# A change to a kernel

A Trainium2 kernel in raw Bass. Each change is traced through the code before it is run; then its result is given, and at the end why.

## The inputs

From the reference program:

~~~python
D_MODEL = 1024
BATCH = 1
SEQ = 512
DEPTH = 1
GRID_W = 64
CTX_LEN = 256
DN_HEADS = 4
DN_DK = 128
DN_DV = 128
DN_QK = DN_HEADS * DN_DK
DN_WIDTH = DN_HEADS * DN_DV
DN_CONV_DIM = 2 * DN_QK + DN_WIDTH
SHORT_CONV = 7
CHUNK = 64
CF_CH = 512
CF_K = 31
D_MIX = DN_WIDTH + CF_CH
OFF_Z = DN_CONV_DIM
OFF_BA = OFF_Z + DN_WIDTH
OFF_CF = OFF_BA + 4 * DN_HEADS
D_IN = OFF_CF + 2 * CF_CH
N_EXPERTS = 64
TOP_K = 6
N_GROUPS = 8
TOPK_GROUPS = 4
D_EXPERT = 256
D_SHARED = 256
ROUTED_SCALE = 2.5
MOE_BLOCK = 128
EPS = 1e-6
DEPTH_2 = 2
HEAD_DIM = 64
D_MIX_2 = D_MODEL
N_GH = 4
GROUP_W = N_GH * HEAD_DIM
IDX_HEADS = 8
IDX_DIM = 64
TOPK_MAX = 256
RET_THETA = 10000.0
GLA_DK = HEAD_DIM // 2
GLA_RANK = 16
GLA_TAU = 16.0
DIFF_DK = HEAD_DIM // 2
ROPE_THETA = 500000.0
ROPE_FRAC = 4
D_FF = 4 * D_MODEL
Q_BLOCK = 128
NEG_INF = -1e30
IN_COLS = sum(IN_SPLITS)
_drawn_inputs = setup_inputs
def setup_inputs(seed=0):
    out = dict(first_inputs(seed))
    for name, value in second_inputs(seed + 1).items():
        if name != "x":
            out[name + "_2"] = value
    return out
def setup_inputs(seed=0):
    import zlib
    import numpy as np
    out = dict(_drawn_inputs(seed))
    spreads = {}
    factors = {'c_ctx': 3.892,
     'dn_norm_g': 2.672,
     'cf_ln_g': 2.974,
     'cf_ln_b': 3.465,
     'attn_pre_g_2': 2.794,
     'attn_post_g_2': 5.723,
     'mlp_pre_g_2': 5.631,
     'mlp_post_g_2': 5.83,
     'gla_ba_2': 5.307,
     'lam_q1_2': 5.341,
     'lam_k1_2': 4.022,
     'lam_q2_2': 8.0,
     'lam_k2_2': 6.051,
     'head_norm_g_2': 5.362}
    for name, (base, spread) in spreads.items():
        noise = np.random.default_rng([zlib.crc32(name.encode()), seed]).standard_normal(out[name].shape)
        drawn = base * np.exp(spread * noise) if base else spread * noise
        out[name] = jnp.asarray(drawn.astype(out[name].dtype))
    for name, factor in factors.items():
        out[name] = (out[name] * factor).astype(out[name].dtype)
    return out
~~~

## The kernel

This version passes the check below. Parts that the changes do not touch are left out, as marked.

~~~python
from contextlib import ExitStack
import math
import numpy as np
import concourse.bass as bass
from concourse import mybir
F32 = mybir.dt.float32
I32 = mybir.dt.int32
U32 = mybir.dt.uint32
ACT = mybir.ActivationFunctionType
ALU = mybir.AluOpType
AX = mybir.AxisListType
P = 128
# ... lines 13 to 282 left out
        before = [max([m for m in range(n) if slot_of[m] == slot_of[n]], default=None) for n in range(len(tiles))]
# ... lines 284 to 1266 left out
        def _(pe):
            cond_pe()
            pe_.wait_ge(silu.sem, 1)
            pe_.wait_ge(ps_zero.sem, 1)
            mod_tile_pe(MOD_SCALE[0])
            norm_pe()
            mod_tile_pe(MOD_SCALE[1])
            mod_turn_pe(MOD_SCALE)
            proj_pe()
            glu_pe(cg_mm, None)
            l2_pe()
            glu_pe(ca_mm, cf_ev)
            ba_pe()
            turn_kv_pe()
            ba_turn_pe()
            z_pe()
            delta_pe()
            heads_pe()
        @block.scalar
        def _(act):
            loads_act(act)
            squares_x_act((0, 1))
            cond_act()
            squares_x_act((2, 3))
            norm_c_act()
            mod_act(MOD_SCALE[:1])
            turned_act()
            mod_act(MOD_SCALE[1:])
            scaled_act()
            mod_act(MOD_SHIFT)
            shift_act()
            proj_act()
            squares_act()
            glu_act()
            l2_act()
            ba_act()
            turned_kv_act()
            ba_rows_act()
            z_act((0,))
            gates_act()
            z_act((1,))
            gates_out_act()
            z_act((2, 3))
            delta_act()
            heads_act()
            later.wait_stored(act)
        @block.vector
        def _(dve):
            cond_dve()
            squares_c_dve()
            norm_x_dve()
            turned_dve()
            scale_dve()
            scaled_dve()
            conv_zero_dve()
            shift_dve()
            proj_dve()
            l2_dve()
            for cch in range(2):
                cf_product_dve(cch)
                cf_conv_dve(cch)
            cf_product_dve(2)
            cf_product_dve(3)
            cf_conv_dve(2)
            gates_in_dve()
            cf_conv_dve(3)
            gates_dve()
            gates_out_dve()
            key_gates_dve()
            delta_dve()
            heads_dve()
NE, GROUPS, KEEP, TOP6 = 64, 8, 4, 6
DE = 256
ROUTED = 2.5
N_BIG, LOOPED, UNROLL, N_EARLY = 16, 2, 2, 3
EMPTY = 65536
N_PAIR = (NE - N_BIG) // 2
N_OVER = 32
N_HUGE = 2
N_STATIC = N_PAIR + N_BIG + N_HUGE - LOOPED
# ... lines 1347 to 1352 stand in the diff
BK_GLOWER, BK_ELOWER, BK_STEPS = BK_IOTA + P, BK_IOTA + P + 64, BK_IOTA + P + 128
BK_EARLY, BK_FIRST, BK_DEST = BK_STEPS + 4, BK_STEPS + 4 + NE, BK_STEPS + 5 + NE
BK_COLS = BK_DEST + NT * TOP6
CI_PAIR, CI_BIG = 4, 4 + 2 * N_PAIR
CI_OVER = CI_BIG + N_BIG
def moe_constants():
    c = np.zeros((P, BK_COLS), np.float32)
    i = np.arange(P)
    c[:, BK_ID:BK_ID + P] = np.eye(P)
    c[:, BK_STRICT:BK_STRICT + P] = i[:, None] < i[None]
    c[:, BK_ONES:BK_ONES + P] = 1.0
    c[:, BK_TOK:BK_TOK + NT] = i[:, None] + P * np.arange(NT)[None]
    c[:, BK_IOTA:BK_IOTA + P] = i[None]
    g = np.arange(GROUPS)
    c[:, BK_GLOWER:BK_GLOWER + 64] = (g[None, :] < g[:, None]).reshape(-1)[None]
    c[:, BK_ELOWER:BK_ELOWER + NE] = np.arange(NE)[None] < i[:, None]
    c[:, BK_STEPS:BK_STEPS + 4] = P * np.arange(4)[None]
    first = np.maximum(N_EARLY - np.arange(NE), 0) * 1024.0
    c[0, BK_EARLY:BK_EARLY + NE] = first
    c[0:NE, BK_FIRST] = first
    for t in range(NT):
        c[:, BK_DEST + t * TOP6:BK_DEST + (t + 1) * TOP6] = (t * P + i[:, None]) * 8 + np.arange(TOP6)[None] - EMPTY
    return c
def moe(nc, X, mod, b_mod, g_ffn, router_w, router_bias, w_gate, w_up, w_down, s_gate, s_up, s_down,
        g_final, consts, XN, tile_src, tile_dst, tile_loaded, first_vectors, vectors_loaded, unit, first_rs):
    pe_, act_, dve_, pool_ = nc.tensor, nc.scalar, nc.vector, nc.gpsimd
    h_rows = nc.dram_tensor("h_rows", [T, D], F32).ap()
    y_rows = nc.dram_tensor("y_rows", [T * 8, D], F32).ap()
    with Scope(nc) as ctx:
        def sb(name, cols, parts=P, dt=F32):
            return ctx.enter_context(nc.sbuf_tensor(f"{name}_m", [parts, cols], dt))
        def sig(name):
            return Signal(ctx, nc, f"{name}_m")
        HT = sb("hT", KD * T)
        SH = sb("shared", NT * D)
        W = sb("w", 3 * 6144)
        GY = sb("rows_io", 2 * RING_IO * D)
        GA, YB = GY[:, 0:RING_IO * D], GY[:, RING_IO * D:2 * RING_IO * D]
        GT = sb("gatheredT", 2 * D)
        SAS = sb("shared_act", 2 * D)
        K = sb("consts", BK_COLS)
        VR, VC, MC = sb("vrows", P), sb("vcols", 64), sb("modcols", 16)
        S = sb("small", 64)
        SA, AT = sb("silu", 2 * DE), sb("aT", 2 * DE)
        RW = sb("router", KD * NE)
        RB = sb("rbias", NE)
        R = [sb(f"route{i}", NT * NE) for i in range(7)]
        R4 = sb("eights", NT * 64)
        SL = sb("slots", NT * 8)
        WK = sb("slotw", NT * 8)
        SLI, ADR = sb("sloti", NT * 8, dt=I32), sb("addr", NT * 8, dt=I32)
        TABF = sb("tablef", NBLK)
        TAB, DST = sb("table", NBLK + UNROLL, dt=I32), sb("dest", NBLK, dt=I32)
        IDX, IDY = sb("index", RING_IO, dt=I32), sb("indexy", RING_IO, dt=I32)
        CI = sb("passes", CI_OVER + N_OVER, dt=I32)
        CF = sb("passesf", 4 + N_OVER)
        CB = sb("ranks", 16)
        OR, M2 = sb("order", NE), sb("rank_rows", 3 * NE + N_OVER + 1)
        JK = sb("junk", 2 * NE)
        RS = sb("spread_rows", 3 * NE)
        GB = sb("gateb", D)
        GF = sb("gfinal", D)
        PS = ctx.enter_context(nc.psum_tensor("ps_m", [P, 8, 512], F32))
        x3 = X[:, :].rearrange("p (t d) -> p t d", t=NT)
        sh3 = SH[:, :].rearrange("p (t d) -> p t d", t=NT)
        xn = XN[:, :].rearrange("p (t d) -> p t d", t=NT)
        SQV = HT[:, 2 * D:4 * D]
        hT = HT[:, :].rearrange("p (k t) -> p k t", k=KD)
        rw = RW[:, :].rearrange("p (k e) -> p k e", k=KD)
        ident, strict, ones = K[:, BK_ID:BK_ID + P], K[:, BK_STRICT:BK_STRICT + P], K[:, BK_ONES:BK_ONES + P]
        ms, rs = S[:, 0:8], S[:, 8:12]
        minus_half = S[:, 40:44]
        own_v, own_a, own_g = sig("dve"), sig("act"), sig("pool")
        gu_cols = [W[:, r * 6144:r * 6144 + 4096] for r in range(3)] + [HT[:, :]]
        dn_cols = [W[:, r * 6144 + 4096:(r + 1) * 6144] for r in range(3)] + [XN[:, 0:2048]]
        gu_w = [c.rearrange("p (m k n) -> p k m n", k=KD, m=2) for c in gu_cols]
        dn_w = [c.rearrange("p (k n) -> p k n", k=2) for c in dn_cols]
        row_k = [GA[:, r * D:(r + 1) * D].rearrange("p (q k) -> p k q", k=KD) for r in range(RING_IO)]
        act_k = SA[:, DE:2 * DE].rearrange("p (q k) -> p k q", k=2)
        ld_const, ld_vec, ld_row, ld_rw, ld_sh, ld_shd = (sig(n) for n in ("ld_const", "ld_vec", "ld_row", "ld_rw", "ld_sh", "ld_shd"))
# ... lines 1433 to 1571 left out
        cnt, above_n, ties, rank, big, cap, base, tmp, extra, nob, upto, jump, before, huge, behind = [CB[0:NE, n:n + 1] for n in range(15)]
        order_p = PS[:, 6, 64:64 + NE]
        base_row, cap_row, jump_row = [RS[:, n * NE:(n + 1) * NE].rearrange("p (o e) -> p o e", o=1).to_broadcast([P, NT, NE]) for n in range(3)]
        def ranks_dve():
# ... lines 1576 to 1589 left out
            V.tensor_scalar(huge, rank, N_EARLY - 0.5, float(P), ALU.is_gt, ALU.mult).then_inc(own_v.sem, own_v.up())
            V.tensor_scalar(behind, rank, N_EARLY + N_HUGE - 0.5, float(P), ALU.is_gt, ALU.mult).then_inc(own_v.sem, own_v.up())
# ... lines 1592 to 1600 left out
            V.tensor_scalar(tmp, rank, 64.0, float(64 * N_BIG + N_PAIR * P), ALU.mult, ALU.add).then_inc(own_v.sem, own_v.up())
            V.tensor_scalar(huge, rank, N_EARLY + 0.5, float(P), ALU.is_gt, ALU.mult).then_inc(own_v.sem, own_v.up())
# ... lines 1603 to 1700 left out
                V.scalar_tensor_tensor(o, sel[:, t * NE:(t + 1) * NE], SL[:, t * 8 + k:t * 8 + k + 1], wd[:, t * NE:(t + 1) * NE],
                                       ALU.is_equal, ALU.mult, accum_out=WK[:, t * 8 + k:t * 8 + k + 1]).then_inc(own_v.sem, own_v.up())
            V.wait_ge(own_v.sem, own_v.n)
        hot_part = [XN[:, t * TOP6 * P:(t + 1) * TOP6 * P].rearrange("p (k n) -> p k n", k=TOP6) for t in range(NT)]
        hot_block = [[GT[:, (t * TOP6 + k) * NBLK:(t * TOP6 + k + 1) * NBLK] for k in range(TOP6)] for t in range(NT)]
        def counts_pe():
            pe_.wait_ge(ro_mask.sem, 1)
            early = K[:, BK_EARLY:BK_EARLY + NE]
            pe_.matmul(PS[:, 0, 0:NE], ones, early, start=True, stop=False)
            for j in range(NT):
                pe_.matmul(PS[:, 0, 0:NE], ones, mask[:, j * NE:(j + 1) * NE], start=False, stop=j == NT - 1)
            pe_.matmul(PS[0:NE, 0, NE:NE + 1], early, ones[:, 0:1], start=True, stop=False)
            for j in range(NT):
                mm = pe_.matmul(PS[0:NE, 0, NE:NE + 1], mask[:, j * NE:(j + 1) * NE], ones[:, 0:1], start=False, stop=j == NT - 1)
            mm.then_inc(ro_cnt.sem, ro_cnt.up())
            for t in range(NT):
                for j in range(t + 1):
                    mm = pe_.matmul(PS[:, 1, t * NE:(t + 1) * NE], strict if j == t else ones, mask[:, j * NE:(j + 1) * NE], start=j == 0, stop=j == t)
            mm.then_inc(ro_pos.sem, ro_pos.up())
        def ranks_pe():
            pe_.wait_ge(ro_rank.sem, 1)
            pe_.wait_ge(rturn.copied.sem, 2 * NT)
            pe_.matmul(order_p, ones[0:NE, :], OR[0:NE, :], start=True, stop=True).then_inc(ro_order.sem, ro_order.up())
            pe_.wait_ge(ro_nob.sem, 1)
            pe_.matmul(PS[0:NE, 6, 0:1], strict[0:NE, 0:NE], nob, start=True, stop=True).then_inc(ro_before.sem, ro_before.up())
            pe_.wait_ge(ro_rows.sem, 1)
            pe_.matmul(PS[:, 7, 0:3 * NE + N_OVER + 1], ones[0:NE, :], M2[0:NE, :], start=True, stop=True).then_inc(ro_spread.sem, ro_spread.up())
        def table_pe(t):
            pe_.wait_ge(ro_hot.sem, (t + 1) * (TOP6 + 1))
            for k in range(TOP6):
                mm = pe_.matmul(PS[:, 0, 0:NBLK], hot_part[t][:, k, :], hot_block[t][k], start=t == 0 and k == 0, stop=t == NT - 1 and k == TOP6 - 1)
            if t == NT - 1:
                mm.then_inc(ro_tab.sem, ro_tab.up())
        sg_mm, sg_silu, sg_a, sd_mm, sd_ev = (sig(n) for n in ("sg_mm", "sg_silu", "sg_a", "sd_mm", "sd_ev"))
        shw = SH[:, :].rearrange("p (m k n) -> p k m n", k=KD, m=2)
        shd = XN[:, 2048:4096].rearrange("p (k n) -> p k n", k=2)
        sa = SAS[:, 0:2 * 512].rearrange("p (c t) -> p c t", c=2)
        sa_sig = SAS[:, 1024:2048].rearrange("p (c t) -> p c t", c=2)
        def shared_pe(c, m, k0=0, k1=KD):
            pe_.wait_ge(ld_sh.sem, 16 * 2)
            for k in range(k0, k1):
                mm = pe_.matmul(PS[:, 2 + 2 * c + m, :], shw[:, k, m, c * P:(c + 1) * P], hT[:, k, :], start=k == 0, stop=k == KD - 1)
            if m == 1 and k1 == KD:
                mm.then_inc(sg_mm.sem, sg_mm.up())
        def shared_down_pe(n):
            t, half = n // 2, n % 2
            if n == 0:
                pe_.wait_ge(sg_a.sem, 2)
                pe_.wait_ge(ld_shd.sem, 16)
            if n >= 2:
                pe_.wait_ge(sd_ev.sem, n - 1)
            for c in range(2):
                mm = pe_.matmul(PS[:, 6 + n % 2, :], sa[:, c, t * P:(t + 1) * P], shd[:, c, half * 512:(half + 1) * 512], start=c == 0, stop=c == 1)
            mm.then_inc(sd_mm.sem, sd_mm.up())
        def shared_silu_act():
            for c in range(2):
                act_.wait_ge(sg_mm.sem, c + 1)
                act_.activation(sa_sig[:, c, :], PS[:, 2 + 2 * c, :], ACT.Silu).then_inc(sg_silu.sem, sg_silu.up())
        def shared_down_act(n):
            act_.wait_ge(sd_mm.sem, n + 1)
            act_.activation(SH[:, n * 512:(n + 1) * 512], PS[:, 6 + n % 2, :], ACT.Copy).then_inc(sd_ev.sem, sd_ev.up())
        def shared_dve(c):
            dve_.wait_ge(sg_silu.sem, c + 1)
            dve_.tensor_tensor(sa[:, c, :], sa_sig[:, c, :], PS[:, 3 + 2 * c, :], ALU.mult).then_inc(sg_a.sem, sg_a.up())
        ga_loaded = [sig(f"ga_loaded{r}") for r in range(RING_IO)]
        ix_set, iy_set = [sig(f"ix_set{r}") for r in range(RING_IO)], [sig(f"iy_set{r}") for r in range(RING_IO)]
        y_stored = [sig(f"y_stored{r}") for r in range(RING_IO)]
        x_mm, x_ev, gu_mm, gu_silu, gu_a, at_mm, at_ev, dn_mm, dn_done, dn_ev_a, dn_ev_v = (
            sig(n) for n in ("x_mm", "x_ev", "gu_mm", "gu_silu", "gu_a", "at_mm", "at_ev", "dn_mm", "dn_done", "dn_ev_a", "dn_ev_v"))
        padded, y_all = sig("padded"), sig("y_all")
        hg = [GT[:, i * D:(i + 1) * D].rearrange("p (k s) -> p k s", k=KD) for i in range(2)]
        block_of, experts_of, resident = [], [], []
        def single_passes(r):
            both = N_EARLY <= r < N_EARLY + N_HUGE
            first = N_PAIR + r + min(max(r - N_EARLY, 0), N_HUGE)
            for half in range(2 if both else 1):
                block_of.append(first + half)
                experts_of.append([CI_BIG + r])
                resident.append(half == 1)
        for n in range(N_EARLY):
# ... lines 1781 to 1788 stand in the diff
                block_of.append(pair)
                experts_of.append([CI_PAIR + 2 * pair, CI_PAIR + 2 * pair + 1])
                resident.append(False)
                pair += 1
        slots_of, loads, freed_by = [], [], []
        for s in range(N_STATIC):
            if resident[s]:
                slots_of.append(slots_of[-1])
                freed_by[-1] = s
                continue
            slots_of.append([(len(loads) + n) % W_SLOTS for n in range(len(experts_of[s]))])
            loads += [(s, column) for column in experts_of[s]]
            freed_by += [s] * len(experts_of[s])
        n_loads = len(loads)
        static_loads = [sum(1 for j in range(n_loads) if j % W_SLOTS == w) for w in range(W_SLOTS)]
        static_rows = [sum(1 for s in range(N_STATIC) if s % RING_IO == r) for r in range(RING_IO)]
        loop_slot = [n_loads % W_SLOTS, (n_loads - 1) % W_SLOTS]
        loop_ring = [N_STATIC % RING_IO, (N_STATIC - 1) % RING_IO]
        for r in range(UNROLL):
            slots_of.append([loop_slot[r]])
        def weights_at(s, w):
            return sum(1 for j in range(n_loads) if j % W_SLOTS == w and loads[j][0] <= s)
        def rows_at(s):
            return sum(1 for q in range(s + 1) if q % RING_IO == s % RING_IO)
        def trips(eng):
            eng.wait_ge(ro_count.sem, 2)
            n = eng.value_load(CI[0:1, 0:1], min_val=LOOPED + UNROLL - 1, max_val=LOOPED + UNROLL - 1 + N_OVER)
            return n // UNROLL
        def sp_fetch(sp):
            def fetch_gate_up(e, w):
                for m, src in enumerate((w_gate, w_up)):
                    sp.dma_start(gu_w[w][:, :, m, :], src[bass.ds(e, 1), :, :].rearrange("o (p k) n -> p (o k) n", p=P)).then_inc(w_loaded[w].sem, 16)
            def fetch_down(e, w):
                sp.dma_start(dn_w[w], w_down[bass.ds(e, 1), :, :].rearrange("o (p k) n -> p (o k) n", p=P)).then_inc(dn_loaded[w].sem, 16)
            return fetch_gate_up, fetch_down
        def sp_early(sp):
            fetch_gate_up, fetch_down = sp_fetch(sp)
            for e in range(N_EARLY):
                fetch_gate_up(e, e)
                fetch_down(e, e)
        def sp_blocks(sp):
            fetch_gate_up, fetch_down = sp_fetch(sp)
            sp.wait_ge(ro_passes.sem, 1)
            def gate_up(j):
                e = sp.value_load(CI[0:1, loads[j][1]:loads[j][1] + 1], min_val=0, max_val=NE - 1)
                if j >= W_SLOTS:
                    sp.wait_ge(gu_mm.sem, freed_by[j - W_SLOTS] + 1)
                elif j == 3:
                    sp.wait_ge(sg_mm.sem, 2)
                fetch_gate_up(e, j % W_SLOTS)
            def down(j):
                e = sp.value_load(CI[0:1, loads[j][1]:loads[j][1] + 1], min_val=0, max_val=NE - 1)
                if j >= W_SLOTS:
                    sp.wait_ge(dn_done.sem, freed_by[j - W_SLOTS] + 1)
# ... lines 1843 to 1851 stand in the diff
                    down(j - 1)
            down(n_loads - 1)
            n = trips(sp)
            with sp.Fori(0, n) as i:
                for r in range(UNROLL):
                    e = sp.value_load(CI[0:1, bass.ds(i * UNROLL + (CI_OVER - LOOPED + r), 1)], min_val=0, max_val=NE - 1)
                    sp.wait_ge(gu_mm.sem, i * UNROLL + (N_STATIC + r - 1))
                    fetch_gate_up(e, loop_slot[r])
                    sp.wait_ge(dn_done.sem, i * UNROLL + (N_STATIC + r - 1))
                    fetch_down(e, loop_slot[r])
        def pool_blocks():
            def gather(s):
                if s >= RING_IO:
                    pool_.wait_ge(x_mm.sem, s - RING_IO + 1)
                pool_.indirect_dma_start(out=GA[:, s % RING_IO * D:(s % RING_IO + 1) * D], out_offset=None, in_=h_rows,
                                         in_offset=bass.IndirectOffsetOnAxis(ap=TAB[:, block_of[s]:block_of[s] + 1].bitcast(U32), axis=0),
                                         bounds_check=T - 1, oob_is_err=False).then_inc(ga_loaded[s % RING_IO].sem, 16)
            def scatter(s):
                pool_.wait_ge(dn_ev_a.sem, s + 1)
                pool_.wait_ge(dn_ev_v.sem, s + 1)
                pool_.indirect_dma_start(out=y_rows, out_offset=bass.IndirectOffsetOnAxis(ap=DST[:, block_of[s]:block_of[s] + 1].bitcast(U32), axis=0),
                                         in_=YB[:, s % RING_IO * D:(s % RING_IO + 1) * D], in_offset=None,
                                         bounds_check=T * 8 - 1, oob_is_err=False).then_inc(y_stored[s % RING_IO].sem, 16)
            def gather_loop(r, block, done, times):
                g = loop_ring[r]
                pool_.wait_ge(x_mm.sem, done)
                pool_.tensor_copy(IDX[:, g:g + 1], TAB[:, bass.ds(block, 1)]).then_inc(ix_set[g].sem, 1)
                pool_.wait_ge(ix_set[g].sem, times)
                pool_.nop(nofuse=True)
                pool_.indirect_dma_start(out=GA[:, g * D:(g + 1) * D], out_offset=None, in_=h_rows,
                                         in_offset=bass.IndirectOffsetOnAxis(ap=IDX[:, g:g + 1].bitcast(U32), axis=0),
                                         bounds_check=T - 1, oob_is_err=False).then_inc(ga_loaded[g].sem, 16)
            def scatter_loop(r, block, done, times):
                g = loop_ring[r]
                pool_.wait_ge(dn_ev_a.sem, done)
                pool_.wait_ge(dn_ev_v.sem, done)
                pool_.tensor_copy(IDY[:, g:g + 1], DST[:, bass.ds(block, 1)]).then_inc(iy_set[g].sem, 1)
                pool_.wait_ge(iy_set[g].sem, times)
                pool_.nop(nofuse=True)
                pool_.indirect_dma_start(out=y_rows, out_offset=bass.IndirectOffsetOnAxis(ap=IDY[:, g:g + 1].bitcast(U32), axis=0),
                                         in_=YB[:, g * D:(g + 1) * D], in_offset=None,
                                         bounds_check=T * 8 - 1, oob_is_err=False).then_inc(y_stored[g].sem, 16)
            first = FIRST_OVER - LOOPED
            pool_.wait_ge(padded.sem, 1)
            pool_.wait_ge(ro_table.sem, 1)
            for s in range(RING_IO + 1):
                gather(s)
            for s in range(N_STATIC):
                if s + RING_IO + 1 < N_STATIC:
                    gather(s + RING_IO + 1)
                elif s == N_STATIC - 3:
                    gather_loop(0, first, N_STATIC - 2, 1)
                elif s == N_STATIC - 1:
                    gather_loop(1, first + 1, N_STATIC, 1)
                if s >= 1:
                    scatter(s - 1)
            n = trips(pool_)
            with pool_.Fori(0, n) as i:
                gather_loop(0, i * UNROLL + (first + UNROLL), i * UNROLL + (N_STATIC + 1), i + 2)
                scatter_loop(1, i * UNROLL + (first - 1), i * UNROLL + N_STATIC, i + 1)
                gather_loop(1, i * UNROLL + (first + UNROLL + 1), i * UNROLL + (N_STATIC + 2), i + 2)
                scatter_loop(0, i * UNROLL + first, i * UNROLL + (N_STATIC + 1), i + 1)
            scatter_loop(1, n * UNROLL + (first - 1), n * UNROLL + N_STATIC, n + 1)
        def turn_pe(s, ring, landed, done):
            pe_.wait_ge(ga_loaded[ring].sem, landed)
            if s > 0:
                pe_.wait_ge(x_ev.sem, 2 * done)
            for half in range(2):
                for k in range(4):
                    mm = pe_.transpose(PS[:, half, k * P:(k + 1) * P], row_k[ring][:, 4 * half + k, :], ident)
            mm.then_inc(x_mm.sem, 1)
        def gate_up_pe(s, slots, landed, done):
            for w, count in zip(slots, landed):
                pe_.wait_ge(w_loaded[w].sem, count * 32)
            pe_.wait_ge(x_ev.sem, 2 * done + 2)
            if s > 0:
                pe_.wait_ge(gu_a.sem, done)
            rows = P // len(slots)
            for k in range(KD):
                for h, w in enumerate(slots):
# ... lines 1932 to 2303 left out
def layers(nc, X, x_out, c_2, positions, mods, next_mod_w, params, consts, first_ring, first_loaded, unit, VR, ld_vec, first_rs):
    pe_, act_, dve_, pool_ = nc.tensor, nc.scalar, nc.vector, nc.gpsimd
    NL = len(params)
    with Scope(nc) as ctx:
# ... lines 2308 to 2793 left out
        def top_dve(i, between):
            s = (i + 1) * P
            for n in range(TOPK // 8):
# ... lines 2797 to 2799 left out
                if n in between:
                    between[n]()
# ... lines 2802 to 3833 left out
        def vector_attention(l):
# ... lines 3835 to 3839 left out
            between = {4 * i + h: (lambda i=i, h=h: attend_max_dve(l, i, h)) for i in range(2) for h in range(4)}
            between[8] = lambda: attend_y_dve(0)
            between.update({9 + h: (lambda h=h: attend_max_dve(l, 2, h)) for h in range(4)})
            between[13] = lambda: attend_y_dve(1)
            top_dve(3, between)
# ... lines 3845 to 4042 left out
~~~

## The check

Each version is built for the chip and then run in the instruction-level simulator with its race detector on. The run must end, and the outputs must be finite and agree with the reference within bounds. A version can fail by a data race, a semaphore race, a deadlock, NaN or inf, wrong values, a read of memory that it has not written, or a refusal by the build. The simulator fills memory that was never written with NaN and refuses most reads of bytes that still belong to an earlier tile.

## Change 1, to the kernel above

~~~diff
--- before.py
+++ after.py
@@ -1347,6 +1347,7 @@
 FIRST_OVER = N_PAIR + N_BIG + N_HUGE
 NBLK = FIRST_OVER + N_OVER
 W_SLOTS, RING_IO = 4, 3
+LEAD, TRAIL = 4, 3
 WEIGHTS_AT, SHARED_AT = 3, 3
 DIAG_AT = SHARED_AT + 2 * NT
 BK_ID, BK_STRICT, BK_ONES, BK_TOK, BK_IOTA = 0, P, 2 * P, 3 * P, 3 * P + NT
@@ -1781,8 +1782,10 @@
             single_passes(n)
         bigs, pair = N_EARLY, 0
         rest = N_PAIR + N_BIG - LOOPED - N_EARLY
+        between = rest - LEAD - TRAIL
         for s in range(rest):
-            if (s + 1) * (rest - N_PAIR) // rest > s * (rest - N_PAIR) // rest:
+            m = s - LEAD
+            if 0 <= m < between and (m + 1) * (rest - N_PAIR) // between > m * (rest - N_PAIR) // between:
                 single_passes(bigs)
                 bigs += 1
             else:
@@ -1843,9 +1846,9 @@
                 elif j == 3:
                     sp.wait_ge(ro_tab.sem, 1)
                 fetch_down(e, j % W_SLOTS)
+            gate_up(N_EARLY)
             down(N_EARLY)
             sp.dma_start(shd, s_down.rearrange("(k p) n -> p k n", p=P)).then_inc(ld_shd.sem, ld_shd.up(16))
-            gate_up(N_EARLY)
             for j in range(N_EARLY + 1, n_loads):
                 gate_up(j)
                 if j > N_EARLY + 1:
~~~

### Trace

1. Hunks, in order.
 - `LEAD, TRAIL = 4, 3`: two new Python constants.
 - The schedule loop now places singles only for `0 <= m < between`. It alters `block_of`, `experts_of`, `resident`, and through them `slots_of`, `loads`, `freed_by`.
 - `sp_blocks`: `gate_up(N_EARLY)` goes ahead of `down(N_EARLY)` and the `shd` load. It touches HT (slot 3), `XN[:, 0:2048]`, `XN[:, 2048:4096]`, and waits on `sg_mm` and `ro_tab`.

2. Totals. N_PAIR = 24 and N_STATIC = 24+16+2-2 = 40. `rest` = 35, singles 11, `between` = 28. Over m = 0..27 the floor rises 11 times, so 11 singles and 24 pairs are placed. With 3 early singles and two second halves (r = 3, 4), that makes 3+11+2+24 = 40 blocks. Loads are 14+48 = 62 as before, so `static_loads` and `loop_slot` = [2, 1] keep their values.

3. Order by hand. The old rule gave a single at s=3 (44//35 = 1) and at s=34 (385//35 = 11 against 374//35 = 10), so the last static block was single r=13. The new rule gives s=0..5 pairs and s=6 a single (m=2, 33//28 = 1), which fills blocks 9 and 10 with r=3. At m=27, s=31, comes r=13 as block 36. Then s=32, 33, 34 are pairs 21, 22, 23 in blocks 37, 38, 39.

4. Does the SP swap deadlock? `gate_up(3)` waits `sg_mm` >= 2, which needs `ld_sh` and hT. `shared_down_pe` needs `ld_shd` only after `sg_a` >= 2, which follows `sg_mm`. Block 3 needs slot 3's gate/up weights as well as its down weights. No printed path makes `sg_mm` wait for `shd` or for `down(3)`. The overwrite of `hot_part` (XN columns 0..3071) still comes after `ro_tab`, because `down(3)` precedes the `shd` DMA on SP. HT's other PE readers precede `sg_mm` or not in left-out lines; nothing printed shows a conflict.

5. Are weight slots reused early? Load 3 starts block 3 with loads 3, 4 in slots 3, 0. `gate_up(4)` waits `gu_mm` >= 1, and `gate_up(5)` waits `gu_mm` >= 2. Consecutive pairs use two slots each, and `freed_by` names the block that last uses them. At the end, block 38 has loads 58, 59 (slots 2, 3) and block 39 has loads 60, 61 (slots 0, 1). The loop's first fetch into slot 2 waits `gu_mm` >= 39, so block 38 is finished. Its second, into slot 1, waits >= 40, so block 39 is finished. These waits hold.

6. Does the static-to-loop hand-over accept a pair as block 39? The static loop in Pool runs `if s >= 1: scatter(s - 1)` for s = 0..39, so it scatters 0..38 using `block_of`. Block 39 is left to `scatter_loop(1, i * UNROLL + (first - 1), i * UNROLL + N_STATIC, i + 1)`. `first = FIRST_OVER - LOOPED` = 42-2 = 40, so trip 0 copies `DST[:, 39]`. The minimum of `trips` is 3//2 = 1, so this call always runs.

7. Which column belongs to block 39? In the old order it was r=13, and `single_passes` gives 24+13+2 = 39, which agrees with the hard-coded column. Now `block_of[39]` is 23. `gather(39)` fetches by `TAB[:, 23]`, yet the result is scattered by `DST[:, 39]`. `DST[:, 23]` is never used by any scatter: the static calls cover the other 39 columns, and the loop starts at 39.

8. Consequence. The rows of `y_rows` owned by pair 23 are never stored, and expert r=13's rows, stored at block 36, are overwritten by unrelated data. Is that overwrite a race? Blocks 36 and 39 both use ring 0; the YB reuse wait that would order them is left out, so no race is shown. `y_rows` is a fresh `nc.dram_tensor` with no printed fill. If either expert of pair 23 received a token, the combine of that token picks up NaN. With 512*6/64 = 48 tokens per expert on average, that is likely. If pair 23 is empty, the overwritten rows still give finite wrong values.

9. The PE's treatment of block 39 across the hand-over is in left-out lines, and `slots_of[39]` now has two slots where the loop ring was built for one. The Pool fault stands without it.

10. Ranking: the mis-addressed scatter of block 39 is certain on every schedule. The unwritten rows are most likely to appear as NaN in the output, ahead of plain wrong values. The SP swap looks sound. The forecast is a failure with NaN.

Verdict before the run: it produces NaN or inf (chance of passing: 4 in 100).

### Result

The version produced NaN or inf.

~~~text
NonfiniteError: y_rows has 1024 nan elements, 0.26041666666666663%
~~~

## Trying a fix

Steps 7 and 8 found it: pair 23's rows in `y_rows` are never stored. The message's 1024 NaN elements equal one row of D; 0.2604% makes the read 384 rows. The loop hand-over also likely assumes a single, so r=13 must stay last, after the trailing pairs.

~~~diff
--- before.py
+++ after.py
@@ -1783,8 +1783,8 @@
         bigs, pair = N_EARLY, 0
         rest = N_PAIR + N_BIG - LOOPED - N_EARLY
-        between = rest - LEAD - TRAIL
+        between = rest - LEAD - TRAIL - 1
         for s in range(rest):
             m = s - LEAD
-            if 0 <= m < between and (m + 1) * (rest - N_PAIR) // between > m * (rest - N_PAIR) // between:
+            if s == rest - 1 or 0 <= m < between and (m + 1) * (rest - N_PAIR - 1) // between > m * (rest - N_PAIR - 1) // between:
                 single_passes(bigs)
                 bigs += 1
~~~

Ten singles fall in m = 0..26, s = 31, 32 and 33 are pairs, and s = 34 is r=13. Then `block_of[39]` is 39, which `scatter_loop` reads, and load 61 sits in slot 1, matching `loop_slot[1]`. The totals stay 40 blocks and 62 loads. Four leading and three trailing pairs remain. The risk left is the earlier `gate_up(N_EARLY)` or a left-out line tied to the old order; both look small. Chance of passing: 88 in 100.

The patched version passed the check.

The run confirms that the check passes with r=13 last; the patched version was not run on a chip. The patch cures the fault, since block 39 is again the single in column 39. It gives up the pair at s = 34. The count of four leading pairs above is only what `LEAD` fixes: the first single of the patched rule falls at m = 2, so the pairs at s = 0 to 5 are six, as in the change. The swap in `sp_blocks` was not tested alone. That the hand-over needs a single guessed at left-out lines; mending Pool's column for block 39 instead would rest on them too.

## Why change 1 failed

Rule, from the code: the last static block must be the one whose column the loop hard-codes, because the static scatters stop one block short and the loop stores the last. Before the change the placing rule always ended on a single at s = 34, which kept the two in step. By the code, a chip would also mis-address the store: missing rows hold old DRAM contents and others are overwritten (not run).

The trace in hindsight. Steps 6 and 7 decided it, and both hold.

Step 8 left open whether pair 23 held any token; the NaN elements answer yes. Its average of 48 tokens per expert was a likelihood argument, not a count for that pair, whose rank lines are left out.

Step 4's remark on HT readers and step 9 rested on left-out lines. The patched version keeps the SP swap, so the check found no fault in it there; it also makes block 39 a single again, so step 9's two-slot doubt does not arise in it.

To carry over. When a change reorders a statically built schedule whose tail a loop finishes with hard-coded indices, find, for gather and for scatter apart, the first block that the loop's index formula serves. Where the table also has an entry for that block, the two must agree. Here block 39 is gathered by the table and stored by the formula, whose first column is 39; the hard-coded columns for gathers start only at block 40, in the `gather_loop` calls ahead of the loop.
